# A change to a kernel

A Trainium2 kernel in raw Bass. Each change is traced through the code before it is run; then its result is given, and at the end why.

## The inputs

From the reference program:

~~~python
D_MODEL = 1024
BATCH = 1
SEQ = 512
DEPTH = 2
N_A_LAYERS = DEPTH // 2
N_B_LAYERS = DEPTH - N_A_LAYERS
D_SSM = D_MODEL
SSM_GROUP = 16
N_GROUPS = D_SSM // SSM_GROUP
STATE = 64
N_HEADS = 16
HEAD_DIM = 64
D_ATT = N_HEADS * HEAD_DIM
D_FF = 2816
CONV_W = 3
Q_BLOCK = 128
EPS = 1e-6
DT_MIN = 1e-3
DT_MAX = 1e-1
CTX_LEN = 256
GRID_W = 64
ROPE_BASE = 10000.0
GQA_HEADS = 8
GQA_KV_HEADS = 2
GQA_HEAD_DIM = 64
MLA_HEADS = 8
MLA_Q_RANK = 256
MLA_KV_RANK = 128
MLA_NOPE_DIM = 64
MLA_ROPE_DIM = 32
MLA_V_DIM = 64
ATTN_WIDTH = GQA_HEADS * GQA_HEAD_DIM + MLA_HEADS * MLA_V_DIM
ATTN_SPLITS = (GQA_HEADS * GQA_HEAD_DIM, GQA_KV_HEADS * GQA_HEAD_DIM, GQA_KV_HEADS * GQA_HEAD_DIM,
               MLA_Q_RANK, MLA_KV_RANK, MLA_ROPE_DIM, ATTN_WIDTH)
ATTN_IN = (GQA_HEADS + 2 * GQA_KV_HEADS) * GQA_HEAD_DIM + MLA_Q_RANK + MLA_KV_RANK + MLA_ROPE_DIM + ATTN_WIDTH
HY_WIDTH = D_MODEL
HY_ORDER = 2
HY_SHORT = 3
HY_BANDS = 16
HY_EMB = 1 + 2 * HY_BANDS
HY_FFN = 64
def setup_inputs(seed=0):
    out = dict(first_inputs(seed))
    for name, value in second_inputs(seed + 1).items():
        if name != "x":
            out[name + "_2"] = value
    return out
def setup_inputs(seed=0):
    import zlib
    import numpy as np
    out = dict(_drawn_inputs(seed))
    spreads = {}
    factors = {'norm_mix': 5.403,
     'norm_ffn': 2.794,
     'norm_kv': 5.363,
     'norm_final': 2.871,
     'ssm_a_re': 8.0,
     'ssm_b_re': 3.208,
     'ssm_b_im': 3.172,
     'ssm_c_re': 3.218,
     'ssm_c_im': 3.164,
     'ffn_conv_b': 8.0,
     'ctx_2': 3.129,
     'ada_b_2': 4.483,
     'norm_w_2': 4.952,
     'attn_q_norm_2': 8.0,
     'attn_k_norm_2': 8.0,
     'mla_q_norm_2': 8.0,
     'mla_kv_norm_2': 8.0,
     'hy_conv_b_2': 21.495,
     'hy_ffn_b1_2': 4.393,
     'hy_ffn_b2_2': 3.472,
     'hy_freq_2': 8.0}
    for name, (base, spread) in spreads.items():
        noise = np.random.default_rng([zlib.crc32(name.encode()), seed]).standard_normal(out[name].shape)
        drawn = base * np.exp(spread * noise) if base else spread * noise
        out[name] = __import__('jax').numpy.asarray(drawn.astype(out[name].dtype))
    for name, factor in factors.items():
        out[name] = (out[name] * factor).astype(out[name].dtype)
    return out
~~~

## The kernel

This version passes the check below. Parts that the changes do not touch are left out, as marked.

~~~python
from contextlib import ExitStack
import numpy as np
import concourse.bass as bass
from concourse import mybir
ALU = mybir.AluOpType
ACT = mybir.ActivationFunctionType
AX = mybir.AxisListType
F32 = mybir.dt.float32
F32R = mybir.dt.float32r
P = 128
D = 1024
KT = D // P
L = 512
LC = 256
LA = LC + L
F = 2816
FT = F // P
# ... lines 18 to 24 left out
PANEL = 8 * 256
SLOTS = 4
HALF = KT * P
HALVES = 2 * FT + 3 * KT
BIG = 29760
# ... lines 30 to 38 left out
for _name, _w in (("mix0", 8), ("mix1", 8), ("ffn0", 8), ("ffn1", 8), ("kv", 8), ("final", 8), ("nw0", 8),
                  ("nw1", 8), ("final2", 8), ("conv0", 4 * FT), ("conv1", 4 * FT), ("adab0", 24), ("adab1", 24),
# ... lines 41 to 45 left out
MATS = {n: i for i, n in enumerate(("ident", "ones", "negtri", "negones", "blk", "rope", "ropem", "later"))}
def build(nc, A, out):
    ctx = ExitStack()
    with ctx:
        def sb(name, w):
            return ctx.enter_context(nc.sbuf_tensor(name, [P, w], F32))
        def sem(name):
            return ctx.enter_context(nc.semaphore(name))
# ... lines 54 to 56 left out
        sq = sb("sq", 4 * L)
        rms = sb("rms", L)
# ... lines 59 to 61 left out
        masks = ctx.enter_context(nc.sbuf_tensor("masks", [P, 2, P], mybir.dt.bfloat16))
        with nc.sbuf_tensor("Hb", [P, KT * L], F32) as Hb, nc.sbuf_tensor("ring", [P, SLOTS * PANEL], F32) as ring, \
                nc.sbuf_tensor("big", [P, BIG], F32) as big:
            pass
        with nc.sbuf_tensor("h_hi", [P, KT * L], F32R) as h_hi, nc.sbuf_tensor("raw", [P, 4 * HALF], F32) as raw, \
                nc.sbuf_tensor("h_lo", [P, KT * L], F32R) as h_lo, nc.sbuf_tensor("f_hi", [P, FT * L], F32R) as f_hi, \
                nc.sbuf_tensor("f_lo", [P, FT * L], F32R) as f_lo, nc.sbuf_tensor("w_hi", [P, 2 * HALF], F32R) as w_hi, \
                nc.sbuf_tensor("w_lo", [P, 2 * HALF], F32R) as w_lo, \
                nc.sbuf_tensor("ffn_buf", [P, BIG - 2 * FT * L - 4 * HALF], F32) as ffn_buf:
            pass
        ctx.enter_context(nc.sbuf_tensor("rest", [P, KT * L + SLOTS * PANEL + BIG], F32))
        H = Hb[:, :].rearrange("p (k t) -> p k t", k=KT)
        psum = ctx.enter_context(nc.psum_tensor("psum", [P, 8, 512], F32))
        spec = nc.dram_tensor("spec", [2, 2, 2, P, 2048], F32, kind="Internal").ap()
        def mat(n):
            return mats[:, MATS[n] * P:(MATS[n] + 1) * P]
        def col(n, i=0, r=P):
            return cols[0:r, COLS[n] + i:COLS[n] + i + 1]
        bank_full = [sem(f"bank_full{b}") for b in range(8)]
        bank_free = [sem(f"bank_free{b}") for b in range(8)]
        slot_full = [sem(f"slot_full{s}") for s in range(SLOTS)]
        raw_full = [sem(f"raw_full{s}") for s in range(4)]
        S = {n: sem(n) for n in (
            "consts_in", "x_in0", "x_in1", "x_in2", "x_in3", "ssm_in", "sq_ready", "sq_used", "h_ready", "x_ready",
# ... lines 86 to 92 stand in the diff
            "arg_ready")}
        freed, filled, last_release, tile = [0] * 8, [0] * 8, [None] * 8, {}
        turn = [0]
        def take(pe, key, bank=None, n=1, release=None):
            if bank is None:
                bank = turn[0] % 8
                turn[0] += 1
            for r in {last_release[b] for b in range(bank, bank + n)} - {None}:
                pe.wait_ge(*r)
            filled[bank] += 1
            if release is None:
                freed[bank] += 1
                release = (bank_free[bank], freed[bank])
            for b in range(bank, bank + n):
                last_release[b] = release
            assert key not in tile, key
            tile[key] = (bank, filled[bank], release)
            return psum[:, bank:bank + n, :] if n > 1 else psum[:, bank, :]
        def ps(key, n=1):
            b = tile[key][0]
            return psum[:, b:b + n, :] if n > 1 else psum[:, b, :]
        def full(key):
            return bank_full[tile[key][0]], tile[key][1]
        def free(key):
            return tile[key][2]
        def fills(ins, key):
            ins.then_inc(bank_full[tile[key][0]], 1)
        def frees(ins, key):
            ins.then_inc(bank_free[tile[key][0]], 1)
        slots_used = [SLOTS]
        loads, occupant, loaded, ring_turn = [], [[] for _ in range(SLOTS)], [0] * SLOTS, [0]
        def panel(pe, src, kts, width=256):
            s = ring_turn[0] % slots_used[0]
            ring_turn[0] += 1
            loads.append([src, ring[:, s * PANEL:s * PANEL + kts * width], slot_full[s], occupant[s]])
# ... lines 128 to 135 left out
        def half_panel(pe, src, kts):
# ... lines 137 to 139 left out
            loads.append([src, raw[:, (n % 4) * HALF:(n % 4) * HALF + kts * P], raw_full[n % 4], after])
# ... lines 141 to 154 left out
        for name_, count_ in (("glu", 16), ("ffn0", HALVES), ("k", 8), ("q", 8), ("wo", 8), ("ffn1", HALVES), ("hy", 32),
# ... lines 156 to 158 left out
        def split_buf(name, k):
            if name == "kv":
                return HV[:, k, :]
            return sq[:, (2 + k % 2) * L:(3 + k % 2) * L] if name == "nw1" else scr[:, (k % 4) * L:(k % 4 + 1) * L]
        NW1_ROWS = ((0, 1, 2), (3, 4, 5), (6, 7))
        SPLIT_AT = {n: KT * i for i, n in enumerate(("ffn0", "kv", "mix1", "ffn1", "nw1"))}
        def sm_scale(n):
            return (HD ** -0.5) if n < 32 else 96 ** -0.5
        block = ctx.enter_context(nc.Block())
# ... lines 168 to 200 left out
        def ada_weights(j):
            v = (ffn_buf[:, 4 * L:4 * L + HALF], sq[:, 0:HALF])[j % 2] if j < ADA_UP else \
                Hb[:, (j % 2) * HALF:(j % 2 + 1) * HALF]
            return v.rearrange("p (k n) -> p k n", k=KT)
        def ada_sums(j):
            v = sq[:, HALF:2 * HALF] if j < ADA_UP else Hb[:, 2 * HALF:3 * HALF]
# ... lines 207 to 213 left out
        LN_ = [scr[:, 0:ZW], sq[:, 0:ZW]]
# ... lines 215 to 219 left out
        QM = bigv(0, 4096).rearrange("p (h t) -> p h t", h=8)
# ... lines 221 to 233 left out
        KPE = Hb[:, 0:LA]
# ... lines 235 to 247 left out
        OCS = sq[:, 0:1024].rearrange("p (a n) -> p a n", a=2)
# ... lines 249 to 255 left out
        HID = sq[:, 0:1024].rearrange("p (a t) -> p a t", a=2)
# ... lines 257 to 260 left out
        def norm_src(name):
            if name == "ctx":
                return [XC[:, k, :] for k in range(KT)], LC, "ones", D
            if name[:2] == "q_":
                return [QA[:, int(name[2]), :]], L, "blk", HD
            if name == "kc":
                return [KA2[:, 0:LC]], LC, "blk", HD
            if name == "kl":
                return [KA2[:, LC:LA]], L, "blk", HD
            if name == "cq":
                return [CQ[:, k, :] for k in range(2)], L, "ones", 2 * P
            if name == "cc":
                return [CKV[:, 0:LC]], LC, "ones", P
# ... lines 274 to 279 stand in the diff
            n_sq = [0]
            nh = [0]
            def norm(name):
                src, n, m, _ = norm_src(name)
                o = take(pe, ("norm", name))
# ... lines 285 to 295 stand in the diff
                for p_ in range(nb):
                    s, wp = panel(pe, w[p_][:, :], kts)
                    for m in range(ms):
                        key = (name, ms * p_ + m)
                        o = take(pe, key, release=x_release(x_base, ms * p_ + m))
                        for k in range(kts):
                            if wait and p_ == 0 and m == 0:
                                wait(k)
                            i = pe.matmul(o[:, 0:n], wp[:, k, m * P:(m + 1) * P], src(k), start=k == 0,
                                          stop=k == kts - 1)
                        fills(i, key)
# ... lines 307 to 309 left out
            def h_wait(k):
                pe.wait_ge(S["h_ready"], nh[0] + k + 1)
            pe.wait_ge(S["consts_in"], 32)
            norm("mix0")
            for nb in range(4):
                s, wp = panel(pe, A["ssm_w_in"][nb][:, :], KT)
                for jt in range(2):
                    key = ("u", nb, jt)
                    o = take(pe, key)
                    for jj in range(2):
                        for k in range(KT):
                            if nb == 0 and jt == 0 and jj == 0:
                                h_wait(k)
                            t0 = (2 * jt + jj) * P
                            i = pe.matmul(o[:, jj * 256:jj * 256 + 256], H[:, k, t0:t0 + P], wp[:, k, :],
                                          start=k == 0, stop=k == KT - 1)
                    fills(i, key)
                panel_done(s, full(key))
            nh[0] += 8
            for t in range(16):
                key = ("bt", t)
                o = take(pe, key)
                if t == 0:
                    pe.wait_ge(S["ba_ready"], 1)
                for i_ in range(4):
                    r, g = t // 8, (t % 8) * 4 + i_
                    i = pe.transpose(o[:, i_ * P:(i_ + 1) * P], BA[:, r, g, :], mat("ident"))
                fills(i, key)
            for t in range(8):
# ... lines 339 to 343 left out
                o = take(pe, key)
                for g_ in range(8):
                    for jp in range(2):
                        i = pe.matmul(o[jp * 64:jp * 64 + 64, g_ * 64:g_ * 64 + 64],
                                      UTM[jp * 64:jp * 64 + 64, 8 * t + g_, :, :].rearrange("p j h -> p (j h)"),
                                      mat("ident")[jp * 64:jp * 64 + 64, jp * 64:jp * 64 + 64], start=True, stop=True)
                fills(i, key)
            for t in range(8):
                key = ("V", t)
                o = take(pe, key)
# ... lines 354 to 365 left out
                fills(i, key)
            for t in range(8):
                key = ("K", t)
                o = take(pe, key)
# ... lines 370 to 376 left out
                fills(i, key)
            pe.wait_ge(S["t_in"], 128)
            pe.wait_ge(S["t_in_pool"], 128)
            tiles = [take(pe, ("Y", t)) for t in range(8)]
# ... lines 381 to 426 left out
            def h_hi_wait(name):
                return lambda k: pe.wait_ge(S["h_hi"], SPLIT_AT[name] + k + 1)
            def h_lo_wait(name):
                return lambda k: pe.wait_ge(S["h_lo"], SPLIT_AT[name] + k + 1)
# ... lines 431 to 440 left out
            def ffn(l):
# ... lines 442 to 446 left out
                for m in range(KT):
                    key = (f"down{l}", m)
                    o = take(pe, key, release=x_release(8 + 16 * l, m))
                    for kc in range(3):
# ... lines 451 to 462 left out
                        else:
                            fills(i, key)
# ... lines 465 to 468 left out
            norm("kv")
            lin_split(lambda t: ("k", t), A["kv_k"], 8, h_hi_wait("kv"), h_lo_wait("kv"))
            leave_halves(full(("k", 7)))
            slots_used[0] = 2
            for nb in range(4):
                s, wp = panel(pe, A["kv_v"][nb][:, :], KT)
                for tp in range(2):
                    key = ("v", nb, tp)
                    o = take(pe, key)
                    for t_ in range(2):
                        for k in range(KT):
                            t0 = (2 * tp + t_) * P
                            i = pe.matmul(o[:, t_ * 256:t_ * 256 + 256], HV[:, k, t0:t0 + P], wp[:, k, :],
                                          start=k == 0, stop=k == KT - 1)
                    fills(i, key)
                panel_done(s, full(key))
            enter_halves([])
            lin_split(lambda t: ("q", t), A["attn_w_q"], 8, h_hi_wait("mix1"), h_lo_wait("mix1"))
            def zblk(o, i, lo=0):
                return o.rearrange("p b n -> p (b n)")[:, ZAT[i] + lo:ZAT[i] + L - P * i]
            def scores(h):
                key = ("z", h)
                o = take(pe, key, bank=3 * (h % 2), n=3)
# ... lines 492 to 496 left out
                for i in (0, 1, 3, 2):
                    m = pe.matmul(zblk(o, i), KZ[:, h, i * P:(i + 1) * P], Q[:, h // 2, i * P:L],
                                  start=i != 3, stop=False, skip_group_check=True)
                    m = pe.matmul(zblk(o, i)[:, 0:P], masks[:, 0, :], masks[:, 1, :], start=False, stop=False,
                                  skip_group_check=True)
                fills(m, key)
            def cumulate(h):
                pe.wait_ge(S["sp_raw"], h + 1)
                o = ps(("z", h), 3)
                sp, sums = SP[h % 2], SPSUM[h % 2]
                for i in range(4):
                    pe.matmul(zblk(o, i), mat("negtri"), sp[:, ZAT[i]:ZAT[i] + L - P * i], start=False, stop=True,
                              skip_group_check=True)
                later = [(2, P, sp[:, ZAT[3]:ZAT[3] + P]), (1, P, sp[:, ZAT[2]:ZAT[2] + P]),
                         (0, P, sp[:, ZAT[1]:ZAT[1] + P]), (1, 2 * P, sums[:, 2 * P:3 * P]), (0, 2 * P, sums[:, 0:2 * P])]
                pe.wait_ge(S["sp_sum"], 3 * (h + 1))
                for i, lo, v in later:
                    w = v.shape[1]
                    m = pe.matmul(zblk(o, i, lo)[:, 0:w], mat("negones"), v, start=False, stop=True, skip_group_check=True)
                m.then_inc(S["cum_done"], 1)
            def values(h):
# ... lines 518 to 521 left out
                if h % 2 == 0:
                    take(pe, ("o", h // 2), bank=6 + (h // 2) % 2)
                o = ps(("o", h // 2))
                pe.wait_ge(*free(("z", h)))
                for i in range(4):
                    m = pe.matmul(o[64 * (h % 2):64 * (h % 2) + 64, i * P:L], VT[:, i, h * HD:(h + 1) * HD],
                                  WT[h % 2][:, ZAT[i]:ZAT[i] + L - P * i], start=i == 0, stop=i == 3,
                                  skip_group_check=True)
                if h % 2:
                    fills(m, ("o", h // 2))
                else:
                    m.then_inc(S["pv_done"], 1)
# ... lines 534 to 542 left out
            lin_split(lambda t: ("wo", t), A["attn_w_o"], 8, o_wait, o_wait, x_base=16)
            ffn(1)
            leave_halves(full(("up1", 2 * FT - 1)))
            slots_used[0] = SLOTS
            norm("final")
            norm("nw0")
            norm("ctx")
# ... lines 550 to 555 stand in the diff
            s, wp = panel(pe, A["in_kv"][0][:, :], KT)
            for seg, (a, b) in enumerate(((0, LC), (LC, LA))):
                key = ("ka", seg)
                o = take(pe, key)
                for k in range(KT):
                    i = pe.matmul(o[:, 0:b - a], wp[:, k, 0:P], HA[:, k, a:b], start=k == 0, stop=k == KT - 1)
                fills(i, key)
            for t2 in range(2):
                key = ("va", t2)
                o = take(pe, key)
                for t_ in range(3):
                    for k in range(KT):
                        t0 = (3 * t2 + t_) * P
                        i = pe.matmul(o[:, t_ * P:(t_ + 1) * P], HA[:, k, t0:t0 + P], wp[:, k, P:2 * P],
                                      start=k == 0, stop=k == KT - 1)
                fills(i, key)
# ... lines 572 to 574 left out
            for seg, (a, b) in enumerate(((0, LC), (LC, LA))):
                for what, c0, c1, r0 in (("ckv", 0, P, 0), ("kpe", P, 160, 64)):
                    key = (what, seg)
                    o = take(pe, key)
# ... lines 579 to 581 left out
                    fills(i, key)
            panel_done(s, full(key))
            lin("gate", A["in_gate"], 4, lat, beside=lambda m: norm(SMALL_NORMS[m]))
            norm(SMALL_NORMS[8])
            pe.wait_ge(S["qkv_ready"], len(SMALL_NORMS) + 1)
            for t in range(5):
                key = ("rot", t)
                o = take(pe, key)
                fills(pe.matmul(o, mat("rope"), QA[:, t, :] if t < 4 else KA2[:, LC:LA], start=True, stop=True), key)
            s, wp = panel(pe, A["mla_w_uq"][0][:, :], 2, width=768)
            for h in range(8):
                key = ("qm", h)
                o = take(pe, key)
                for k in range(2):
                    i = pe.matmul(o[0:96, :], wp[:, k, h * 96:(h + 1) * 96], CQ[:, k, :], start=k == 0, stop=k == 1)
                fills(i, key)
            panel_done(s, full(key))
            s, wp = panel(pe, A["mla_w_ukv"][0][:, :], 1, width=1024)
            for h in range(8):
                for seg, (a, b) in enumerate(((0, LC), (LC, LA))):
                    key = ("km", h, seg)
                    o = take(pe, key)
                    fills(pe.matmul(o[0:64, 0:b - a], wp[:, 0, h * 64:(h + 1) * 64], CKV[:, a:b], start=True,
                                    stop=True), key)
            for t in range(6):
                key = ("vm", t)
                o = take(pe, key)
                fills(pe.matmul(o, CKV[:, t * P:(t + 1) * P], wp[:, 0, 512:1024], start=True, stop=True), key)
            panel_done(s, full(key))
            def sm_rotm(h):
                key = ("rotm", h)
                o = take(pe, key, bank=7)
                if h < 8:
                    pe.wait_ge(*free(("qm", h)))
                    src = QM[64:96, h, :]
                else:
                    pe.wait_ge(*free(("kpe", 1)))
                    src = KPE[64:96, LC:LA]
                fills(pe.matmul(o[64:96, :], mat("ropem")[64:96, 0:32], src, start=True, stop=True), key)
            def sm_scores(n):
                h, qt = n // 4, n % 4
                key = ("s", n)
                o = take(pe, key, bank=2 * (n % 2), n=2)
# ... lines 625 to 639 left out
                fills(i, key)
# ... lines 641 to 710 left out
            for u in range(4):
# ... lines 712 to 714 left out
                for f in range(2):
                    for a, (tab, par) in enumerate(((FWDC, 0), (FWDC, 1), (FWDS, 0), (FWDS, 1))):
# ... lines 717 to 723 left out
                        fills(i, key)
            enter_halves([full(("f", 1, 1, 3))])
            lin_split(lambda t: (f"z{t // 8}" if t < 24 else "zg", t % 8), A["hy_in"], 32, h_hi_wait("nw1"), h_lo_wait("nw1"),
# ... lines 727 to 729 left out
            def z_turn(o_, hf):
                for t in range(4):
                    key = ("zt", o_, hf, t)
                    o = take(pe, key)
                    for c in range(4):
# ... lines 735 to 738 left out
                        i = pe.transpose(o[:, c * P:(c + 1) * P], Z0[:, k, p0:p0 + 255:2], mat("ident"))
                    fills(i, key)
            def z_spectrum(o_, hf, f):
                u = 4 * o_ + 2 * hf + f
                for a, (tab, par) in enumerate(((FWDC, 0), (FWDC, 1), (FWDS, 0), (FWDS, 1))):
                    key = ("sp", u, a)
                    o = take(pe, key)
# ... lines 746 to 750 left out
                    fills(i, key)
            def z_back(o_, hf):
                for c in range(4):
                    key = ("y", o_, 4 * hf + c)
                    o = take(pe, key)
# ... lines 756 to 763 left out
                    fills(i, key)
# ... lines 765 to 783 left out
            norm("final2")
        @block.sync
        def _(sp):
            def put(dst, src, s):
                sp.dma_start(dst, src).then_inc(S[s], 16)
# ... lines 789 to 795 left out
            for src, dst, landed, after in loads:
                for w in after:
                    sp.wait_ge(*w)
                sp.dma_start(dst, src).then_inc(landed, 16)
            for i in range(4):
                sp.wait_ge(S["out_done"], 2 * i + 2)
                put(out[:, 2 * i:2 * i + 2, :], X[:, 2 * i:2 * i + 2, :], "result_out")
            sp.wait_ge(S["result_out"], 64)
        @block.scalar
        def _(act):
            steps = [0]
            def step(i):
                i.then_inc(S["act_step"], 1)
                steps[0] += 1
# ... lines 810 to 817 stand in the diff
                    if k >= 4:
                        act.wait_ge(S["sq_used"], n_used[0] + k - 3)
                    act.activation(sq[:, (k % 4) * L:(k % 4) * L + n], s, ACT.Square).then_inc(S["sq_ready"], 1)
                n_used[0] += len(src) - 1
# ... lines 822 to 833 stand in the diff
            def evac(key, dst, src=None, func=ACT.Copy, **kw):
                act.wait_ge(*full(key))
                frees(act.activation(dst, ps(key) if src is None else src, func, **kw), key)
            def split_hi(n):
                act.wait_ge(raw_full[n % 4], 16 * (n // 4 + 1))
                for w in half_gate.get(n, []):
# ... lines 840 to 843 left out
                act.activation(w_hi[:, (n % 2) * HALF:(n % 2) * HALF + w], raw[:, (n % 4) * HALF:(n % 4) * HALF + w],
                               ACT.Copy).then_inc(S["w_hi"], 1)
            def split_rows(name, ks=range(KT)):
                for k in ks:
                    act.wait_ge(S["h_raw"], SPLIT_AT[name] + k + 1)
                    act.activation(HHI[:, k, :], split_buf(name, k), ACT.Copy).then_inc(S["h_hi"], 1)
            act.wait_ge(S["dve_step"], 1)
            norm("mix0", ready=lambda k: act.wait_ge(S[f"x_in{k // 2}"], 16))
# ... lines 852 to 856 left out
            act.activation(small[:, 616:632], cols[:, COLS["c"]:COLS["c"] + 16], ACT.Silu).then_inc(S["s_lat"], 1)
            for nb in range(4):
                for jt in range(2):
# ... lines 860 to 862 left out
                    frees(act.activation(UTM[:, 16 * nb:16 * nb + 16, 2 * jt:2 * jt + 2, :]
                                         .rearrange("p g j h -> p j g h"), v, ACT.Copy), key)
# ... lines 865 to 869 left out
            for t in range(8):
# ... lines 871 to 874 left out
                frees(act.activation(XST[:, 1:65, :, 4 * t:4 * t + 4].rearrange("p c r g -> p r g c"),
                                     ps(key).rearrange("p (r g c) -> p r g c", r=2, g=4), ACT.Copy), key)
            for t in range(8):
                evac(("K", t), KA[0:32, 4 * t:4 * t + 4, :].rearrange("p g m -> p (g m)"), src=ps(("K", t))[0:32, :])
# ... lines 879 to 882 left out
            for t in range(8):
                key = ("Y", t)
                act.wait_ge(*full(key))
                frees(act.activation(YTM[:, :, 64 * t:64 * t + 64].rearrange("p j (g h) -> p g j h", g=4),
# ... lines 887 to 889 left out
            for m in range(8):
                key = ("YT", m)
                act.wait_ge(*full(key))
                act.activation(HHI[:, m, :].rearrange("p (c j) -> p j c", j=CH),
                               ps(key).rearrange("p (j c) -> p j c", j=CH), ACT.Copy).then_inc(S["yt_hi"], 1)
# ... lines 895 to 900 left out
            def ffn(l):
                n0 = HALVES_AT[f"ffn{l}"]
                norm(f"ffn{l}", ready=x_wait, then=n0 if l else None)
                n_x[0] += 8
                split_rows(f"ffn{l}")
                def silu(m):
# ... lines 907 to 909 left out
                    act.activation(SILU[:, m % 2, :], CONVG[:, m % 2, :], ACT.Silu).then_inc(S["silu_ready"], 1)
                for m in range(FT):
                    if m >= 2:
                        act.wait_ge(S["silu_ready"], FT * l + m - 1)
                    act.wait_ge(*full((f"up{l}", 2 * m)))
                    act.activation(CONVG[:, m % 2, :], ps((f"up{l}", 2 * m)), ACT.Identity,
                                   bias=col(f"conv{l}", 3 * FT + m), scale=col(f"conv{l}", 2 * FT + m)) \
                        .then_inc(S["conv_base"], 1)
# ... lines 918 to 925 left out
            norm("kv", ready=x_wait, then=HALVES_AT["k"])
            split_rows("kv")
            for t in range(8):
# ... lines 929 to 931 left out
                act.wait_ge(S["kz_zero"], t // 2 + 1)
                act.wait_ge(*full(key))
                step(act.activation(KZ[0:64, 2 * t, :], ps(key)[0:64, :], ACT.Copy))
                own()
                frees(act.activation(KZ[64:128, 2 * t + 1, :], ps(key)[64:128, :], ACT.Copy), key)
            split_rows("mix1")
            split_hi(HALVES_AT["q"])
            split_hi(HALVES_AT["q"] + 1)
            for t in range(8):
                split_hi(HALVES_AT["q"] + t + 2)
                evac(("q", t), Q[:, t, :], scale=HD ** -0.5)
            def softplus(h):
# ... lines 944 to 946 left out
                if h >= 2:
                    act.wait_ge(S["sp_raw"], h - 1)
                step(act.activation(LN_[b], z, ACT.Abs))
                own()
                step(act.activation(LN_[b], LN_[b], ACT.Exp, scale=-1.0))
# ... lines 952 to 954 left out
                act.activation(LN_[b], LN_[b], ACT.Ln, bias=1.0).then_inc(S["ln_ready"], 1)
            def weights(h):
                act.wait_ge(S["cum_done"], h + 1)
                if h >= 2:
                    act.wait_ge(*(full(("o", (h - 2) // 2)) if h % 2 else (S["pv_done"], (h - 2) // 2 + 1)))
                z = ps(("z", h), 3).rearrange("p b n -> p (b n)")[:, 0:ZW]
                frees(act.activation(WT[h % 2], z, ACT.Exp), ("z", h))
            for h in range(HEADS):
                softplus(h)
            weights(HEADS - 1)
            for t in range(6):
                split_hi(HALVES_AT["wo"] + t + 2)
            n_x[0] += 8
# ... lines 968 to 976 stand in the diff
            evac(("ka", 1), KA2[:, LC:LA])
            for t2 in range(2):
                evac(("va", t2), VA[:, 3 * t2:3 * t2 + 3, :].rearrange("p s n -> p (s n)"), src=ps(("va", t2))[:, 0:384])
            for t in range(2):
                evac(("cq", t), CQ[:, t, :])
            for seg, (a, b) in enumerate(((0, LC), (LC, LA))):
                evac(("ckv", seg), CKV[:, a:b], src=ps(("ckv", seg))[:, 0:b - a])
                evac(("kpe", seg), KPE[64:96, a:b], src=ps(("kpe", seg))[64:96, 0:b - a])
            for i, name in enumerate(SMALL_NORMS):
# ... lines 986 to 989 left out
                norm(name)
                if i < 8:
                    evac(("gate", i), G2[:, i, :], func=ACT.Silu)
            for h in range(8):
                evac(("qm", h), QM[0:96, h, :], src=ps(("qm", h))[0:96, :])
            for h in range(8):
                for seg, (a, b) in enumerate(((0, LC), (LC, LA))):
                    evac(("km", h, seg), KM[0:64, h, a:b], src=ps(("km", h, seg))[0:64, 0:b - a])
            for t in range(6):
                evac(("vm", t), VM[:, t, :])
            def sm_exp(n):
# ... lines 1001 to 1003 left out
                frees(act.activation(PR[n % 3].rearrange("p (a k) -> p a k", a=2), ps(("s", n), 2)[:, :, 0:384],
                                     ACT.Exp, bias=small[:, 576 + n % 4:577 + n % 4], scale=sm_scale(n),
                                     accum_out=small[:, 580 + n % 4:581 + n % 4]), ("s", n))
            def sm_evac(n):
                if n >= 4:
                    act.wait_ge(*full(("pv", n - 4)))
                evac(("pt", n, 0), PT[:, 0:3, (n % 4) * P:(n % 4 + 1) * P],
                     src=ps(("pt", n, 0))[:, 0:384].rearrange("p (s n) -> p s n", s=3))
# ... lines 1012 to 1016 left out
            norm("nw1", ready=x_wait)
# ... lines 1018 to 1022 left out
            for u in range(4):
# ... lines 1024 to 1031 left out
                if u:
                    split_rows("nw1", NW1_ROWS[u - 1])
            for w in range(3):
                for t in range(8):
                    split_hi(n0 + 8 * w + t + 2)
                    act.wait_ge(*full((f"z{w}", t)))
                    act.activation((Z0, Z1, Z2)[w][:, t, :], ps((f"z{w}", t)), ACT.Identity,
                                   bias=col("hyb", 8 * w + t), scale=col("hyw", 24 + 8 * w + t)) \
                        .then_inc(S["conv_base"], 1)
# ... lines 1041 to 1058 left out
            def z_skip(o_, hf):
                for c in range(4):
# ... lines 1061 to 1064 left out
                    act.activation(rms[:, 0:L] if k % 2 else sq[:, 1024:1536], Z0[:, k, :], ACT.Copy,
                                   scale=col("skip", 8 * o_ + k)).then_inc(S["zs_ready"], 1)
# ... lines 1067 to 1082 left out
            norm("final2", ready=x_wait)
        @block.gpsimd
        def _(pool):
# ... lines 1086 to 1115 left out
            step(pool.tensor_tensor(eye, mat("ident")[0:32, 0:16], mat("ident")[0:32, 16:32], ALU.add))
# ... lines 1117 to 1136 left out
            for n in range(HALVES):
                split_lo(16 + n)
                for j in [j for j in range(48) if ADA_ISSUE[j] == n]:
                    if j == 1:
                        pool.wait_ge(*free(("norm", "ffn0")))
# ... lines 1142 to 1151 left out
            for i in range(4):
                pool.memset(KZ[:, 4 * i:4 * i + 4, :], 0.0).then_inc(S["kz_zero"], 1)
                split_lo(HALVES_AT["k"] + 2 + i)
            for n in range(HALVES_AT["k"] + 6, HALVES_AT["ffn1"]):
                split_lo(n)
            for n in range(HALVES_AT["ffn1"], HALVES_AT["hy"]):
# ... lines 1158 to 1161 left out
            pool.dma_start(XC[:, :, :], A["ctx"][:, :, :]).then_inc(S["ctx_in"], 16)
# ... lines 1163 to 1165 left out
            pool.memset(bigv(4096, 2 * LA), 0.0).then_inc(S["kz_zero"], 1)
# ... lines 1167 to 1179 left out
            pool.wait_ge(*full(("norm", "nw1")))
# ... lines 1181 to 1214 left out
        def _(dve):
            steps = [0]
            def step(i):
                i.then_inc(S["dve_step"], 1)
                steps[0] += 1
            def own():
                dve.wait_ge(S["dve_step"], steps[0])
            TT, TS, STT = dve.tensor_tensor, dve.tensor_scalar, dve.scalar_tensor_tensor
# ... lines 1223 to 1228 stand in the diff
            def norm(name, gain, dst, shift=None, sig="h_ready"):
                src, n, _, _ = norm_src(name)
                r = inv_rms(name)
                for k, s in enumerate(src):
                    if shift is None:
                        STT(dst(k), s, gain(k), r, ALU.mult, ALU.mult).then_inc(S[sig], 1)
                    else:
                        step(STT(dst(k), s, gain(k), r, ALU.mult, ALU.mult))
                        if k:
                            dve.wait_ge(S["dve_step"], steps[0] - 1)
                            TS(dst(k - 1), dst(k - 1), shift(k - 1), None, ALU.add).then_inc(S[sig], 1)
                if shift is not None:
                    own()
                    TS(dst(k), dst(k), shift(k), None, ALU.add).then_inc(S[sig], 1)
            step(dve.memset(small[:, 639:640], EPS))
            dve.wait_ge(S["consts_in"], 32)
            dve.tensor_copy(masks[:, 0, :], mat("ident")).then_inc(S["masks_ready"], 1)
            dve.tensor_copy(masks[:, 1, :], mat("later")).then_inc(S["masks_ready"], 1)
            src, n, _, _ = norm_src("mix0")
            r = inv_rms("mix0")
            for k in range(KT):
                for jj in range(4):
                    i = STT(H[:, k, jj * P:(jj + 1) * P].rearrange("p (jp c) -> p jp c", jp=2),
                            X[:, k, :].rearrange("p (c jp jj) -> p jj jp c", jp=2, jj=4)[:, jj, :, :], col("mix0", k),
# ... lines 1253 to 1256 left out
                i.then_inc(S["h_ready"], 1)
# ... lines 1258 to 1291 left out
            def bc(v, a):
                return v.rearrange("p (a g) -> p a g", a=1).broadcast_to([P, a, 32])
# ... lines 1294 to 1314 left out
            step(dve.reciprocal(den, den))
# ... lines 1316 to 1371 left out
            for m in range(8):
# ... lines 1373 to 1375 left out
                frees(TT(HLO[:, m, :].rearrange("p (c j) -> p j c", j=CH), ps(key).rearrange("p (j c) -> p j c", j=CH),
                         HHI[:, m, :].bitcast(F32).rearrange("p (c j) -> p j c", j=CH), ALU.subtract), key)
            for m in range(8):
# ... lines 1379 to 1382 left out
                frees(TT(t, ps(a_), scr[:, (m % 2) * L:(m % 2 + 1) * L], ALU.mult), a_)
# ... lines 1384 to 1395 left out
            def ada_sum(j):
                if j == 0:
                    dve.wait_ge(S["s_lat"], 1)
# ... lines 1399 to 1416 left out
            def ada_reduce(j):
# ... lines 1418 to 1420 left out
                frees(dve.tensor_reduce(av, ps(key)[:, 0:nv * P].rearrange("p (v n) -> p v n", v=nv), AX.X, ALU.add), key)
            def ada_finish():
                for j in range(48):
                    dve.wait_ge(*free(("ada", j)))
                for l in range(2):
                    n = 2 - l
                    av = ada[:, 48 * l:48 * l + 48].rearrange("p (m c) -> p m c", c=2)
                    bv = cols[:, COLS[f"adab{l}"]:COLS[f"adab{l}"] + 24].rearrange("p (m a) -> p m a", a=1) \
                        .broadcast_to([P, 24, n])
                    nv = cols[:, COLS[f"nw{l}"]:COLS[f"nw{l}"] + 8].rearrange("p (m a) -> p m a", a=1) \
                        .broadcast_to([P, 8, n])
# ... lines 1432 to 1436 left out
                    own()
            def norm_split(name, gain, shift=None, ks=range(KT), r=None):
                r, at = inv_rms(name) if r is None else r, SPLIT_AT[name]
                bufs = {"nw1": 2, "kv": KT}.get(name, 4)
                def split_h(k):
                    dve.wait_ge(S["h_hi"], at + k + 1)
# ... lines 1443 to 1448 stand in the diff
                    if shift is not None:
                        step(i)
                    else:
                        i.then_inc(S["h_raw"], 1)
                    if k > ks[0]:
                        split_h(k - 1)
                    if shift is not None:
                        own()
                        TS(v, v, shift(k), None, ALU.add).then_inc(S["h_raw"], 1)
                split_h(ks[-1])
            def ffn(l):
                norm_split(f"ffn{l}", lambda k: col(f"ffn{l}", k))
                def gate(m):
                    dve.wait_ge(S["silu_ready"], FT * l + m + 1)
# ... lines 1463 to 1465 left out
                    frees(TT(g, ps(key), g, ALU.mult), key)
# ... lines 1467 to 1470 left out
                for m in range(FT):
                    key = (f"up{l}", 2 * m)
                    g, z = CONVG[:, m % 2, :], ps(key)
                    dve.wait_ge(S["conv_base"], FT * l + m + 1)
                    dve.wait_ge(*full(key))
                    step(STT(g[:, 1:L], z[:, 0:L - 1], col(f"conv{l}", FT + m), g[:, 1:L], ALU.mult, ALU.add))
                    own()
                    frees(STT(g[:, 2:L], z[:, 0:L - 2], col(f"conv{l}", m), g[:, 2:L], ALU.mult, ALU.add), key)
# ... lines 1479 to 1485 left out
                def beside(m):
                    for j in ADA_DOWN[m - 1] if m else (ADA_UP - 2, ADA_UP - 1):
                        ada_reduce(j)
                    for j in ADA_DOWN[m]:
                        ada_sum(j)
                add_x(f"down{l}", beside=None if l else beside)
# ... lines 1492 to 1503 stand in the diff
                    dve.wait_ge(*full(key))
                    frees(dve.tensor_copy(VT[:, 2 * tp:2 * tp + 2, nb * 256:nb * 256 + 256],
                                          ps(key).rearrange("p (s n) -> p s n", s=2)), key)
            for h in range(HEADS + 2):
                if h < HEADS:
                    dve.wait_ge(S["ln_ready"], h + 1)
                    if h >= 2:
                        dve.wait_ge(S["cum_done"], h - 1)
                    z = ps(("z", h), 3).rearrange("p b n -> p (b n)")[:, 0:ZW]
                    sp, sums = SP[h % 2], SPSUM[h % 2]
                    STT(sp, z, 0.0, LN_[h % 2], ALU.max, ALU.add).then_inc(S["sp_raw"], 1)
                    dve.wait_ge(S["sp_raw"], h + 1)
                    TT(sums[:, 2 * P:3 * P], sp[:, ZAT[2] + P:ZAT[2] + 2 * P], sp[:, ZAT[3]:ZAT[3] + P], ALU.add) \
                        .then_inc(S["sp_sum"], 1)
                    TT(sums[:, 0:P], sp[:, ZAT[1] + P:ZAT[1] + 2 * P], sp[:, ZAT[2]:ZAT[2] + P], ALU.add) \
                        .then_inc(S["sp_sum"], 1)
                    dve.wait_ge(S["sp_sum"], 3 * h + 1)
                    TT(sums[:, P:2 * P], sp[:, ZAT[1] + 2 * P:ZAT[1] + 3 * P], sums[:, 2 * P:3 * P], ALU.add) \
                        .then_inc(S["sp_sum"], 1)
                if h >= 3 and h % 2 == 1:
# ... lines 1524 to 1527 left out
                    frees(TT(HLO[:, t, :], ps(("o", t)), HHI[:, t, :].bitcast(F32), ALU.subtract), ("o", t))
            add_x("wo")
            ffn(1)
            norm("final", lambda k: col("final", k), lambda k: X[:, k, :])
            dve.wait_ge(S["h_ready"], 16)
            norm("nw0", lambda k: adac(0, 1, k), lambda k: HA[:, k, LC:LA], shift=lambda k: adac(0, 0, k))
            norm("ctx", lambda k: adac(0, 1, k, 1), lambda k: HA[:, k, 0:LC], shift=lambda k: adac(0, 0, k, 1))
# ... lines 1535 to 1537 left out
            for name in SMALL_NORMS:
                o = [QA[:, int(name[2]), :]] if name[0:2] == "q_" else outs[name]
                gname = "qn" if name[0:2] == "q_" else gains[name]
                norm(name, lambda k: col(gname, k), lambda k: o[k], sig="qkv_ready")
            dve.wait_ge(S["qkv_ready"], len(SMALL_NORMS) + 1)
            dve.wait_ge(S["rope_in"], 16)
            dve.wait_ge(S["kz_zero"], 5)
            for t in range(5):
# ... lines 1546 to 1549 left out
                frees(TT(rt, ps(key), ROPE[:, 1, :], ALU.mult), key)
# ... lines 1551 to 1562 left out
            def sm_rope(h):
# ... lines 1564 to 1567 left out
                frees(TT(rt, ps(key)[64:96, :], ROPE[64:96, 3, :], ALU.mult), key)
# ... lines 1569 to 1580 left out
            def sm_inv(n):
# ... lines 1582 to 1584 left out
                step(dve.reciprocal(small[:, 616 + n % 8:617 + n % 8], small[:, 580 + n % 4:581 + n % 4]))
                inv_at[n] = steps[0]
            inv_at = {}
            def sm_evac(n):
# ... lines 1589 to 1592 left out
                frees(dve.tensor_copy(PT[:, 3:6, (n % 4) * P:(n % 4 + 1) * P],
                                      ps(key)[:, 0:384].rearrange("p (s n) -> p s n", s=3)), key)
            def sm_divide(n):
# ... lines 1596 to 1600 left out
                frees(TS(OTM[:, (n // 8) % 2, n % 4, (h % 2) * 64:(h % 2) * 64 + 64], ps(key)[:, 0:64],
                         small[:, 616 + n % 8:617 + n % 8], None, ALU.mult), key)
            for n in range(64 + 6):
# ... lines 1604 to 1611 left out
                if n < 9:
                    sm_rope((8 + n) % 9)
                if n >= 13 and n % 8 == 5:
                    t = (n - 13) // 8
                    key = ("o2", t)
                    dve.wait_ge(*full(key))
# ... lines 1618 to 1624 stand in the diff
                kq = scr[0:64, 0:L]
                frees(TS(a, ps(("hid", i_))[0:64, :], col("fw", 1 + i_, 64), col("fw", 0, 64), ALU.add, ALU.mult),
                      ("hid", i_))
                dve.wait_ge(*free(("hid", i_)))
                step(TS(kq, a, 1.0 / TWO_PI, None, ALU.mult))
                own()
# ... lines 1631 to 1639 left out
            def filter_norm(u):
# ... lines 1641 to 1645 left out
                frees(TS(sm, ps(key)[:, 0:4], float(L), None, ALU.mult), key)
                dve.wait_ge(*free(key))
                step(dve.reciprocal(INVN[:, 4 * u:4 * u + 4], sm))
                inv_step[0] = steps[0]
            inv_step = [0]
            def decay(u):
# ... lines 1652 to 1654 left out
                for d, t in FILTERS:
# ... lines 1656 to 1662 left out
                    frees(i, key)
# ... lines 1664 to 1673 left out
            for u in range(4):
# ... lines 1675 to 1678 left out
                for f in range(2):
# ... lines 1680 to 1686 left out
                    for a in (1, 3):
                        dve.wait_ge(*full(ks[a]))
                        frees(dve.tensor_copy(ev[a // 2], ps(ks[a])), ks[a])
# ... lines 1690 to 1694 left out
                    frees(TT(SPO[:, 512:1024], ps(ks[0]), ev[0], ALU.subtract), ks[0])
                    step(TT(SPO[:, 1024:1536], ps(ks[2]), ev[1], ALU.add))
                    frees(TT(SPO[:, 1536:2048], ev[1], ps(ks[2]), ALU.subtract), ks[2])
# ... lines 1698 to 1701 left out
                    if f == 0 and u < 3:
                        norm_split("nw1", lambda k: adac(1, 1, k), lambda k: adac(1, 0, k), NW1_ROWS[u], rms_nw1)
            for w in range(3):
                for t in range(8):
                    key = (f"z{w}", t)
                    g, z = (Z0, Z1, Z2)[w][:, t, :], ps(key)
                    dve.wait_ge(S["conv_base"], 2 * FT + 8 * w + t + 1)
                    dve.wait_ge(*full(key))
                    step(STT(g[:, 1:L], z[:, 0:L - 1], col("hyw", 8 * w + t), g[:, 1:L], ALU.mult, ALU.add))
                    own()
                    i = STT(g[:, 0:L - 1], z[:, 1:L], col("hyw", 48 + 8 * w + t), g[:, 0:L - 1], ALU.mult, ALU.add)
# ... lines 1713 to 1932 left out
~~~

## The check

Each version is built for the chip and then run in the instruction-level simulator with its race detector on. The run must end, and the outputs must be finite and agree with the reference within bounds. A version can fail by a data race, a semaphore race, a deadlock, NaN or inf, wrong values, a read of memory that it has not written, or a refusal by the build. The simulator fills memory that was never written with NaN and refuses most reads of bytes that still belong to an earlier tile. The race detector takes semaphore waits and drains, with what follows from them, as order. Queue order serves between TensorE's matmuls and transposes, except in the row-tile case below; on another engine it does not order a compute instruction's write after an earlier compute instruction's read, whatever the distance. It also counts as data races, when nothing orders them, two engines on one PSUM bank and 32-partition quadrant, reads included; two matmuls from different row tiles of one tiling mode into one bank and quadrant; and two Pool instructions in which different Q7 cores both read or both write the same 16 partitions, the cores being counted from each operand's start partition. A wait on an engine's compute instruction covers its earlier compute instructions. Most reads of SBUF or PSUM bytes last written under another tensor's name are refused, padding included.

## Change 1, to the kernel above

~~~diff
--- before.py
+++ after.py
@@ -86,7 +86,7 @@
             "dve_step", "act_step", "pool_step", "ssm_par_act", "ba_ready", "pw_ready", "hid_one", "d_in", "ada_in0",
             "ada_in1", "w_hi", "w_lo", "w_read", "h_raw", "yt_hi", "h_hi", "h_lo", "gated", "gate_hi", "ada_step",
             "ada_sums", "masks_ready", "ca_ready", "bbz_ready", "x_states", "k_diag", "t_zero", "t_in", "t_in_pool",
-            "conv_base", "silu_ready", "kz_zero", "ln_ready", "sp_raw", "sp_sum", "cum_done", "pv_done", "s_lat",
+            "conv_base", "silu_ready", "kz_zero", "rn_ready", "r_copied", "ln_ready", "sp_raw", "sp_sum", "cum_done", "pv_done", "s_lat",
             "rope_in", "roped", "km_ready", "neg_max", "hid_in", "hid_ready", "dec_in", "absr", "abs_used", "abs_sum",
             "evod", "spec_out", "spec_in0", "spec_in1", "spec_used", "yw", "cs_ready",
             "zs_ready", "z_ready", "gate2", "out_done", "ctx_in", "dft_in", "result_out", "kpe_ready", "qkv_ready",
@@ -274,6 +274,12 @@
             if name == "cl":
                 return [CKV[:, LC:LA]], L, "ones", P
             return [X[:, k, :] for k in range(KT)], L, "ones", D
+        R_RELEASE = {"mix0": ("h_ready", 8), "final": ("h_ready", 16), "nw0": ("h_ready", 24), "ctx": ("h_ready", 32),
+                     "final2": ("out_done", 8)} | {n: ("h_raw", SPLIT_AT[n] + 8) for n in ("ffn0", "kv", "ffn1")}
+        WIDE_NORMS = ("mix0", "ffn0", "kv", "ffn1", "final", "nw0", "ctx", "nw1", "final2")
+        def rows_of(name):
+            i, n = WIDE_NORMS.index(name), norm_src(name)[1]
+            return rms[0:n // 4, (i % 2) * P:(i % 2 + 1) * P]
         SMALL_NORMS = ("q_0", "q_1", "q_2", "q_3", "kc", "kl", "cq", "cc", "cl")
         @block.tensor
         def _(pe):
@@ -285,11 +291,27 @@
                 for k in range(len(src)):
                     pe.wait_ge(S["sq_ready"], n_sq[0] + 1)
                     n_sq[0] += 1
-                    i = pe.matmul(o[:, 0:n], mat(m), sq[:, (k % 4) * L:(k % 4) * L + n], start=k == 0,
-                                  stop=k == len(src) - 1)
+                    if name in WIDE_NORMS:
+                        for j in range(n // P):
+                            t0 = (k % 4) * L + j * P
+                            i = pe.matmul(o[32 * j:32 * j + 32, 0:P], mat("ones")[:, 0:32], sq[:, t0:t0 + P],
+                                          start=k == 0, stop=k == len(src) - 1, skip_group_check=True)
+                    else:
+                        i = pe.matmul(o[:, 0:n], mat(m), sq[:, (k % 4) * L:(k % 4) * L + n], start=k == 0,
+                                      stop=k == len(src) - 1)
                     if k < len(src) - 1:
                         i.then_inc(S["sq_used"], 1)
                 fills(i, ("norm", name))
+                if name in WIDE_NORMS and name != "ctx":
+                    spread(name)
+            def spread(name):
+                key, r, n = ("rb", name), R_RELEASE.get(name), norm_src(name)[1]
+                o = take(pe, key, release=r and (S[r[0]], r[1]))
+                pe.wait_ge(S["rn_ready"], WIDE_NORMS.index(name) + 1)
+                for j in range(n // P):
+                    pick = mat("ident")[0:n // 4, 32 * j:32 * j + 1].broadcast_to([n // 4, P])
+                    i = pe.matmul(o[:, j * P:(j + 1) * P], pick, rows_of(name), start=True, stop=True)
+                fills(i, key)
             def x_release(base, m):
                 return None if base is None else (S["x_ready"], base + m + 1)
             def lin(name, w, nb, src, kts=KT, wait=None, n=L, ms=2, x_base=None, beside=None):
@@ -550,6 +572,7 @@
             nh[0] += 8
             lat = lambda k: HA[:, k, LC:LA]
             lin("qa", A["in_q"], 2, lat, wait=h_wait)
+            spread("ctx")
             nh[0] += 8
             pe.wait_ge(S["h_ready"], nh[0] + 8)
             nh[0] += 8
@@ -810,8 +833,10 @@
             def own():
                 act.wait_ge(S["act_step"], steps[0])
             n_used, n_x = [0], [0]
-            def norm(name, ready=None, rms_free=None, then=None):
+            def norm(name, ready=None, then=None):
                 src, n, _, d = norm_src(name)
+                if name in WIDE_NORMS[2:]:
+                    act.wait_ge(*full(("rb", WIDE_NORMS[WIDE_NORMS.index(name) - 2])))
                 for k, s in enumerate(src):
                     if ready:
                         ready(k)
@@ -822,12 +847,18 @@
                 if then is not None:
                     split_hi(then)
                 act.wait_ge(*full(("norm", name)))
-                if rms_free:
-                    act.wait_ge(*rms_free)
-                frees(act.activation(rms[:, 0:n], ps(("norm", name))[:, 0:n], ACT.Sqrt, bias=eps, scale=1.0 / d),
-                      ("norm", name))
+                if name in WIDE_NORMS:
+                    dst = rows_of(name)
+                    o = ps(("norm", name))[0:n // 4, 0:P]
+                else:
+                    dst, o = rms[:, 0:n], ps(("norm", name))[:, 0:n]
+                frees(act.activation(dst, o, ACT.Sqrt, bias=eps[0:o.shape[0], :], scale=1.0 / d), ("norm", name))
                 if then is not None:
                     split_hi(then + 1)
+                if name in ("kv", "nw1"):
+                    act.wait_ge(*full(("rb", name)))
+                    i = act.activation(rms[:, 0:n], ps(("rb", name)), ACT.Copy)
+                    i.then_inc(S["r_copied"], 1) if name == "kv" else frees(i, ("rb", name))
             eps = small[:, 639:640]
             def x_wait(k):
                 act.wait_ge(S["x_ready"], n_x[0] + k + 1)
@@ -968,9 +999,9 @@
             ffn(1)
             norm("final", ready=x_wait)
             n_x[0] += 8
-            norm("nw0", ready=lambda k: act.wait_ge(S["h_ready"], 8 + k + 1), rms_free=(S["h_ready"], 16))
+            norm("nw0", ready=lambda k: act.wait_ge(S["h_ready"], 8 + k + 1))
             act.wait_ge(S["ctx_in"], 16)
-            norm("ctx", rms_free=(S["h_ready"], 24))
+            norm("ctx")
             for t in range(4):
                 evac(("qa", t), QA[:, t, :])
             evac(("ka", 0), KA2[:, 0:LC], src=ps(("ka", 0))[:, 0:LC])
@@ -1223,6 +1254,10 @@
             def inv_rms(name):
                 _, n, _, _ = norm_src(name)
                 dve.wait_ge(*free(("norm", name)))
+                if name in WIDE_NORMS:
+                    dve.reciprocal(rows_of(name), rows_of(name)).then_inc(S["rn_ready"], 1)
+                    dve.wait_ge(*full(("rb", name)))
+                    return ps(("rb", name))[:, 0:n]
                 step(dve.reciprocal(rms[:, 0:n], rms[:, 0:n]))
                 own()
                 return rms[:, 0:n]
@@ -1443,6 +1478,8 @@
                     TT(HLO[:, k, :], split_buf(name, k), HHI[:, k, :].bitcast(F32), ALU.subtract).then_inc(S["h_lo"], 1)
                 for k in ks:
                     v = split_buf(name, k)
+                    if name == "kv" and k == KT - 1:
+                        dve.wait_ge(S["r_copied"], 1)
                     if k >= bufs:
                         dve.wait_ge(S["h_lo"], at + k - bufs + 1)
                     i = STT(v, X[:, k, :], gain(k), r, ALU.mult, ALU.mult)
@@ -1492,12 +1529,11 @@
                 for j in () if l else ADA_DOWN[7]:
                     ada_reduce(j)
             ffn(0)
-            rms_kv = inv_rms("kv")
-            norm_split("kv", lambda k: col("kv", k), r=rms_kv)
+            norm_split("kv", lambda k: col("kv", k))
             ada_finish()
             for t in range(8):
                 dve.wait_ge(*full(("k", t)))
-            norm_split("mix1", lambda k: col("mix1", k), r=rms_kv)
+            norm_split("mix1", lambda k: col("mix1", k), r=rms[:, 0:L])
             for nb in range(4):
                 for tp in range(2):
                     key = ("v", nb, tp)
@@ -1618,7 +1654,9 @@
                     dve.wait_ge(*free(("gate", t)))
                     frees(TT(G2[:, t, :], ps(key), G2[:, t, :], ALU.mult), key)
             add_x("wo2", lambda m: adac(0, 2, m))
-            rms_nw1 = inv_rms("nw1")
+            inv_rms("nw1")
+            dve.wait_ge(*free(("rb", "nw1")))
+            rms_nw1 = rms[:, 0:L]
             for i_ in range(2):
                 dve.wait_ge(*full(("hid", i_)))
                 a = ARG[0:64, :]
~~~

### Trace

1. The hunks, in order.
- Semaphores `rn_ready` and `r_copied` are added.
- `R_RELEASE`, `WIDE_NORMS`, `rows_of`: a slot `rms[0:n//4, (i%2)*128:(i%2+1)*128]` per wide norm.
- PE `norm`: wide norms sum into four 32-partition quadrants of one bank. New `spread` takes a second bank `("rb", name)`, waits `rn_ready`, and runs matmuls with a broadcast column of `ident` as lhsT.
- PE `spread("ctx")` is placed after `lin("qa")`.
- ACT `norm`: `rms_free` goes, a wait on `full(("rb", name two back))` comes.
- ACT Sqrt writes `rows_of`. For `kv` and `nw1` a Copy of the rb bank goes into `rms[:, 0:n]`.
- The `rms_free` waits (`h_ready` 16, 24) are dropped at the nw0 and ctx calls.
- DVE `inv_rms`: reciprocal on `rows_of`, returns the rb bank.
- DVE `norm_split`: wait `r_copied` at kv, k = 7.
- `mix1` reads `rms[:, 0:L]`.
- `nw1` waits `free(("rb","nw1"))`, then reads `rms[:, 0:L]`.

2. Values. Matmul j has lhsT `ones[:, 0:32]` and rhs `sq[:, t0:t0+128]`, so partitions 32j..32j+31 all hold the sums for tokens 128j..128j+127. The Trainium skill, PSUM — Partial Sum Buffer, states that a first matmul clears written-bits per bank and quadrant, and groups in different quadrants are independent. The four groups therefore accumulate over k = 0..7 without disturbing each other. `spread` picks row 32j through `ident[0:n//4, 32j]` broadcast to 128 columns, so every output partition at columns 128j.. gets tokens of block j. Each is `start=True, stop=True` on disjoint columns and nothing accumulates. For ctx, n = 256: j = 0, 1, partitions 0..63, picks 0 and 32. The arithmetic agrees with the old form.

3. Operands. The outputs start at partitions 0, 32, 64, 96, matching column tiles. The DVE `STT(v, X, gain, r)` now has one PSUM tensor input, which is allowed. On a stationary operand with a zero free step the Trainium skill does not say; this remains an open build risk. `rows_of` is written by Sqrt under the name `rms` before the reciprocal and `spread` read it.

4. Slots. Indices: mix0 0, ffn0 1, kv 0, ffn1 1, final 0, nw0 1, ctx 0, nw1 1, final2 0. A Sqrt into slot i%2 must follow the `spread` matmuls of norm i−2. `act.wait_ge(*full(("rb", ...-2)))` gives this, and those matmuls waited on `rn_ready`, which covers the reciprocal. `rn_ready` counts in DVE call order: mix0 1, ffn0 2, kv 3, ffn1 4, final 5, nw0 6, ctx 7, nw1 8, final2 9, matching index + 1. The removed `rms_free` waits guarded DVE reads of `rms`. For final and nw0 those reads now go to PSUM, so nothing is left unguarded there.

5. Does the ffn1 Sqrt into `rms[:, 128:256]` overwrite what `mix1` still reads? It follows `x_wait` on `x_ready` increments from `add_x("wo")`, which DVE issues after the mix1 STTs. A wait on a DVE instruction covers the earlier ones, so this closes.

6. Does the Copy into `rms[:, 0:512]` overwrite slots in use? For kv it waits `full(("rb","kv"))`, after the slot 0 read. Slot 1 was read by `spread("ffn0")`, earlier on the PE queue and covered by the same wait. The nw1 Copy is covered in the same way for the ctx slot. The mix1 read of `rms` follows the `r_copied` wait on DVE, and the nw1 read follows `free(("rb","nw1"))`. Both reads after write are ordered.

7. Deadlock around final, nw0, ctx. PE order: norm final, spread final, norm nw0, spread nw0, norm ctx, qa, spread ctx. `rn_ready` 5 needs only the final Sqrt. The nw0 squares need `h_ready` 9..16, given after rb final is full. `rn_ready` 6 follows the nw0 Sqrt. `lin("qa")` needs `h_ready` 17..24, given after rb nw0. The five norm and spread tiles plus four qa tiles make nine, so the last qa tile reuses the bank of norm final, freed by its Sqrt. `spread("ctx")` is the tenth and reuses rb final, released at `h_ready` 16. `rn_ready` 7 needs the ctx Sqrt, which precedes the qa evacuations on ACT. ka0 reuses norm nw0, ka1 reuses rb nw0 (`h_ready` 24), va0 reuses norm ctx. No cycle appears in the printed lines.

8. Release values. `SPLIT_AT`: ffn0 0, kv 8, ffn1 24, so releases are `h_raw` 8, 16, 32. Each is the increment of the k = 7 STT, the last read of `r`. For mix0, `h_ready` 8 is the last row. For nw0 with `shift`, `h_ready` 24 comes from the last TS, after the last STT. For kv, `h_raw` 16 follows the `r_copied` wait, so the next PE write to that bank follows the ACT Copy too. The final2 DVE lines are left out.

9. The rb bank for nw1. DVE `inv_rms("nw1")` only waits on `full`, discards the returned view, and reads `rms` afterwards. ACT is the only reader of the bank, which closes it.

10. The rb bank for kv has two readers. ACT runs `act.wait_ge(*full(("rb", name)))` and then `act.activation(rms[:, 0:n], ps(("rb", name)), ACT.Copy)`, all 128 partitions and 512 columns. DVE runs `dve.wait_ge(*full(("rb", name)))` in `inv_rms`, then `STT(v, X[:, k, :], gain(k), r, ...)` with `r = ps(("rb","kv"))[:, 0:512]`. Is the k = 0 STT ordered against the Copy?
- k = 0: `bufs` is 8 for kv, so no `h_lo` wait applies. The waits before it in `inv_rms` are `free(("norm","kv"))`, which is ACT's Sqrt ahead of the Copy, and `full`. The `r_copied` wait stands at `k == KT - 1` alone.
- k = 1: the STT is issued before `split_h(0)`, again with no wait on ACT.
- k = 2: it follows `split_h(0)`, which waits `h_hi` 9, given by `split_rows("kv")` after the Copy on ACT. From here on DVE is ordered after the Copy.
- In the other direction, the waits on ACT before the Copy are `full(("norm","kv"))`, those in `split_hi(then + 1)`, and `full(("rb","kv"))`. The `half_gate` entries and two lines of `split_hi` are left out. The printed waits name no `h_raw` value of 9 or more, and these two halves are split ahead of `split_rows("kv")`, the first printed place where ACT waits on `h_raw` 9.

Both engines are thus released by the same `bank_full` increment. The Trainium skill, PSUM — Partial Sum Buffer, states that a ScalarE read and a VectorE read on one bank and quadrant collide, and the check counts this as a data race. The Copy and the k = 0 and k = 1 STTs share all four quadrants with no order between them.

11. Remaining places. In the small norms the first Sqrt writes `rms[:, 0:512]` over slot 0, read by `spread("ctx")`. It waits `full(("norm","q_0"))`, a later PE instruction, which closes it. `z_skip` writes `rms` long after; its waits are left out. SBUF does not grow.

12. Weighing. The build risk of the broadcast stationary operand would come first but is not shown by any stated rule. The norms mix0 and ffn0 have single readers of their rb banks and close. The first fault that follows from printed lines is step 10: ScalarE and VectorE reading bank `("rb","kv")` without a semaphore between them, unordered on every schedule. The forecast is a data race as a PSUM bank conflict.

Verdict before the run: it fails with a data race (chance of passing: 7 in 100).

### Result

The version failed with a data race.

~~~text
PsumBankConflict: PSUM bank conflict (core 0): Activation READ(psum) and the earlier DVE READ(psum) both use PSUM bank 1, partitions 0-31, and nothing orders them: the earlier instruction is DVE instruction #1184 and engine Activation is only synchronized with DVE instructions through #1182.
Prior Instruction I-16086 : DVE TensorScalarPtr out=[dt.float32@big_set+16896:[[29760, 128], [1, 512]]] in=[dt.float32@X_set+512:[[4096, 128], [1, 512]], dt.float32@cols_set+33:[[432, 128], [1, 1]], dt.float32@psum_set+512:[[4096, 128], [1, 512]]] op0=AluOpType.mult reverse0=False op1=AluOpType.mult reverse1=False apply_transpose=False is_tensor_scalar_addr=False is_scalar_tensor_tensor=True is_tensor_tensor_scan=False negate_second_output=False  update:S[h_raw]++1
Current Instruction I-11208 : ACT Activation wait:S[bank_full1]>=24 out=[dt.float32@rms_set:[[512, 128], [1, 512]]] in=[dt.float32@psum_set+512:[[4096, 128], [1, 512]], 0, 1, 0] func=ActivationFunctionType.Copy  update:S[r_copied]++1
~~~

## Trying a fix

Step 10 found it: ACT I-11208, the Copy waiting on `bank_full1` >= 24, and DVE #1184, an `STT` of `norm_split("kv")`, read bank 1 unordered. The `r_copied` wait must stand before k = 0. `nw1` already waits for its Copy.

~~~diff
--- before.py
+++ after.py
@@ -1479,5 +1479,5 @@
                 for k in ks:
                     v = split_buf(name, k)
-                    if name == "kv" and k == KT - 1:
+                    if name == "kv" and k == 0:
                         dve.wait_ge(S["r_copied"], 1)
                     if k >= bufs:
~~~

Every kv `STT` now follows the Copy, and `h_raw` 16 still releases the bank after both readers. The new risk is a deadlock, if ACT needed `h_raw` 9 before the Copy; the printed waits there name only `sq`, weight halves and `full`, though `half_gate` is left out. Later faults around final, nw0, ctx, nw1 or final2 could have been hidden, but steps 5 to 9 found those closed. Passing is likely. Chance of passing: 83 in 100.

The patched version passed the check.

The run confirms that ordering the Copy before the k = 0 `STT` removes the race without a deadlock (simulator only, not run on a chip). It cures the fault and gives up the overlap of the Copy with the first two kv `STT`s. Reading `rms` for kv, as nw1 does, would also serve. The forecast's "name only `sq`, weight halves and `full`" omits `x_ready`, through `ready=x_wait`; its "closed" overlooks that step 8 left final2 unchecked.

## Why change 1 failed

The deciding rule is in the Trainium skill, PSUM — Partial Sum Buffer: two engines may not use one bank and quadrant unordered, reads included. Before the change the kv `STT`s took `r` from `rms` in SBUF, and ACT alone read the norm bank, so no PSUM bank of this norm had readers on two engines.

A chip would be exposed too (not run): that page reports status 1004 and wrong read data when such reads overlap.

The trace in hindsight. Step 10 decided it, with the right cause. Two details in it are off and leave its conclusion intact: four lines of `split_hi` are left out (840 to 843), not two, and its list of ACT waits before the Copy omits `x_ready`, from `ready=x_wait`, as well as `sq_used`, `full(("rb", "mix0"))` and those in `split_hi(then)`. None of these orders ACT after a kv `STT`.

Step 10 rested partly on left-out lines (`half_gate`, part of `split_hi`). The message settles that they give ACT no order after the k = 1 `STT`, and the passing run that none of them makes ACT wait there for a kv `STT`. The doubt of steps 3 and 12 about the broadcast `pick` operand is settled for the build, which accepted it; on a chip it is not run. Step 8 left the `final2` release unchecked, and the claim of step 12 about a single `mix0` reader rested on partly left-out lines; the patched version passed with both as they were.

To carry over. When a change gives one bank and quadrant of PSUM a reader on a second engine, check that every read by one engine is ordered against the other engine's read, from the first loop trip on. A shared wait on the bank's fill, or a wait before the last trip that only guards the release, does not give that order.
